# A change to a kernel

A Trainium2 kernel in Tile. Each change is traced through the code before it is run; then its result is given, and at the end why.

## The inputs

From the reference program:

~~~python
D_MODEL = 2048
BATCH = 1
SEQ = 256
DEPTH = 2
N_MIXERS = 2
N_S5 = (DEPTH + 1) // 2
N_CONV = DEPTH // 2
S5_GROUP = 16
S5_GROUPS = D_MODEL // S5_GROUP
S5_STATE = 64
S5_CHUNK = 128
DT_MIN = 1e-3
DT_MAX = 1e-1
CONV_WIDTH = 31
D_FF = ((8 * D_MODEL + 3 * 256 - 1) // (3 * 256)) * 256
ALPHA = (2 * DEPTH) ** 0.25
BETA = (8 * DEPTH) ** -0.25
LN_EPS = 1e-5
N_MOD = 6
kernel_name = 'hybrid_s5_conformer_conv_deepnorm_adaln'
_drawn_inputs = setup_inputs
def setup_inputs(seed: int = 0) -> dict:
    key = jax.random.key(seed)
    ks = jax.random.split(key, 24)
    f32 = jnp.float32
    D, G, P, I, F, W = D_MODEL, S5_GROUPS, S5_STATE, S5_GROUP, D_FF, CONV_WIDTH
    nrm = lambda k, shape, s: jax.random.normal(k, shape, f32) * s
    n_idx = jnp.arange(P, dtype=f32)
    return {
        'x': nrm(ks[0], (BATCH, SEQ, D), 1.0),
        'c': nrm(ks[1], (BATCH, D), 1.0),
        'ada_w': nrm(ks[2], (DEPTH, D, N_MOD * D), 0.1 * D ** -0.5),
        'ada_b': nrm(ks[3], (DEPTH, N_MOD * D), 0.01),
        'ln_g': 1.0 + nrm(ks[4], (DEPTH, 2, D), 0.01),
        'ln_b': nrm(ks[5], (DEPTH, 2, D), 0.01),
        's5_lam_re': -0.5 + nrm(ks[6], (N_S5, G, P), 0.01),
        's5_lam_im': math.pi * n_idx + nrm(ks[7], (N_S5, G, P), 0.01),
        's5_log_dt': jax.random.uniform(ks[8], (N_S5, G), f32, math.log(DT_MIN), math.log(DT_MAX)),
        's5_b_re': nrm(ks[9], (N_S5, G, P, I), (2 * I) ** -0.5),
        's5_b_im': nrm(ks[10], (N_S5, G, P, I), (2 * I) ** -0.5),
        's5_c_re': nrm(ks[11], (N_S5, G, I, P), (2 * P) ** -0.5),
        's5_c_im': nrm(ks[12], (N_S5, G, I, P), (2 * P) ** -0.5),
        's5_d': nrm(ks[13], (N_S5, D), 1.0),
        's5_w_glu': nrm(ks[14], (N_S5, D, 2 * D), BETA * D ** -0.5),
        'cv_w_pw1': nrm(ks[15], (N_CONV, D, 2 * D), D ** -0.5),
        'cv_w_dw': nrm(ks[16], (N_CONV, W, D), W ** -0.5),
        'cv_b_dw': nrm(ks[17], (N_CONV, D), 0.01),
        'cv_norm_g': 1.0 + nrm(ks[18], (N_CONV, D), 0.01),
        'cv_norm_b': nrm(ks[19], (N_CONV, D), 0.01),
        'cv_w_pw2': nrm(ks[20], (N_CONV, D, D), BETA * D ** -0.5),
        'ffn_w_gu': nrm(ks[21], (DEPTH, D, 2 * F), D ** -0.5),
        'ffn_w_down': nrm(ks[22], (DEPTH, F, D), BETA * F ** -0.5),
    }
def setup_inputs(seed=0):
    import zlib
    import numpy as np
    out = dict(_drawn_inputs(seed))
    spreads = {}
    factors = {'ada_b': 6.92,
     'ln_g': 2.769,
     'ln_b': 2.701,
     's5_lam_re': 64.0,
     's5_lam_im': 64.0,
     's5_log_dt': 64.0,
     's5_b_re': 64.0,
     's5_b_im': 64.0,
     's5_c_re': 64.0,
     's5_c_im': 64.0,
     'cv_b_dw': 8.0,
     'cv_norm_g': 64.0,
     'cv_norm_b': 64.0}
    for name, (base, spread) in spreads.items():
        noise = np.random.default_rng([zlib.crc32(name.encode()), seed]).standard_normal(out[name].shape)
        drawn = base * np.exp(spread * noise) if base else spread * noise
        out[name] = __import__('jax').numpy.asarray(drawn.astype(out[name].dtype))
    for name, factor in factors.items():
        out[name] = (out[name] * factor).astype(out[name].dtype)
    return out
~~~

## The kernel

This version passes the check below. Parts that the changes do not touch are left out, as marked.

~~~python
import math
from contextlib import ExitStack
import numpy as np
import concourse.bass as bass
import concourse.tile as tile
from concourse import mybir
from concourse.masks import make_identity
from concourse._compat import with_exitstack
F32 = mybir.dt.float32
F32R = mybir.dt.float32r
I32 = mybir.dt.int32
AF = mybir.ActivationFunctionType
ALU = mybir.AluOpType
ADD, SUB, MUL = ALU.add, ALU.subtract, ALU.mult
PSUM = bass.MemoryType.PSUM
P = 128
D = 2048
NCH = D // P
SEQ = 256
# ... lines 20 to 22 left out
CONV_G = 8
# ... lines 24 to 26 left out
EW = SEQ + 2
NS = 64
GI = 16
NPAIR = 64
# ... lines 31 to 34 left out
def _pi_pieces(bits, count):
    rest, pieces = math.pi / 2, []
    for _ in range(count):
# ... lines 38 to 40 left out
        pieces.append(p)
# ... lines 42 to 44 left out
class Ops:
    def __init__(self, nc, eng, pool, name="ops"):
        self.nc, self.e, self.pool, self.n, self.name = nc, eng, pool, 0, name
# ... lines 48 to 50 left out
        return self.pool.tile(list(shape), dtype, tag=self.name + tag if tag else name, name=name, bufs=bufs or 1)
    def ts(self, out, a, s1, op0, s2=None, op1=None):
        if op1 is None:
            self.e.tensor_scalar(out=out, in0=a, scalar1=s1, scalar2=None, op0=op0)
        else:
            self.e.tensor_scalar(out=out, in0=a, scalar1=s1, scalar2=s2, op0=op0, op1=op1)
# ... lines 57 to 63 stand in the diff
        u = self.tmp(k.shape, I32, tag="exp8")
        self.ts(u, t.bitcast(I32), 23, ALU.logical_shift_left)
        return u.bitcast(F32)
    def exp(self, out, x):
        sh = x.shape
        xc, kf, r, z, p = (self.tmp(sh, tag=f"exp{i}") for i in range(5))
        self.ts(xc, x, -150.0, ALU.max, 130.0, ALU.min)
        self.ts(kf, xc, 1.4426950408889634, MUL, MAGIC, ADD)
        self.ts(kf, kf, MAGIC, SUB)
        self.stt(r, kf, -0.693359375, xc, MUL, ADD)
        self.stt(r, kf, 2.12194440e-4, r, MUL, ADD)
        self.tt(z, r, r, MUL)
        self.ts(p, r, 1.9875691500e-4, MUL)
        for c in (1.3981999507e-3, 8.3334519073e-3, 4.1665795894e-2, 1.6666665459e-1):
            self.stt(p, p, c, r, ADD, MUL)
        self.stt(p, p, 5.0000001201e-1, z, ADD, MUL)
# ... lines 80 to 82 left out
        self.ts(k1, k1, MAGIC, SUB)
        self.tt(k2, kf, k1, SUB)
        self.stt(p, p, 1.0, self.pow2(k1), ADD, MUL)
        return self.tt(out, p, self.pow2(k2), MUL)
    def sincos(self, s_out, c_out, x):
        sh = x.shape
        m, kf, r, z, sp, cp = (self.tmp(sh) for _ in range(6))
# ... lines 90 to 126 left out
class S5:
    def __init__(self, tc, const, ident, psum, psum_tag, psum2):
        self.psum2 = psum2
        self.tc, self.nc, self.ident = tc, tc.nc, ident
        self.psum, self.ptag = psum, psum_tag
        self.keep_ctx, self.work_ctx, self.mats_ctx = ExitStack(), ExitStack(), ExitStack()
        self.keep = self.keep_ctx.enter_context(tc.tile_pool(name="s5keep", bufs=1))
        self.cm = self.keep.tile([P, 4, NPAIR, GI], F32, name="cm")
        self.sel = self.keep.tile([P, 4, 2, 32], F32, name="sel")
        for q in range(4):
            p = 2 * (q % 2) + q // 2
            self.nc.vector.tensor_copy(out=self.sel[:, q], in_=bc(ident[:, 32 * p:32 * p + 32], 1, 2))
        self.fold = self.keep.tile([P, 32], F32, name="fold")
        for q in range(1, 4):
            self.nc.gpsimd.tensor_tensor(
                out=self.fold, in0=ident[:, 0:32] if q == 1 else self.fold, in1=ident[:, 32 * q:32 * q + 32], op=ADD)
        self.ap = const.tile([P, 2, NPAIR], F32, name="ap")
        self.qm, self.tq = {}, {}
        w = self.mats_ctx.enter_context(tc.tile_pool(name="s5mats", bufs=1, side="right"))
        self.mb = [w.tile([P, 2, 4, 2, 2, GI], F32, name=f"mb{i}") for i in range(2)]
        self.mc = [w.tile([P, 6, 4, 2, GI], F32, name=f"mc{i}") for i in range(2)]
        self.lz = [w.tile([P, 2, 2, P], F32, name=f"lz{i}") for i in range(2)]
        self.bd = [w.tile([P, P], F32, name=f"bd{i}") for i in range(2)]
        self.dd = [w.tile([P, P], F32, name=f"dd{i}") for i in range(2)]
        self.rh = [w.tile([P, 4, 2, HALF], F32, name=f"rho{i}") for i in range(2)]
        for i in range(2):
            for m in (self.mb, self.mc, self.bd, self.rh):
                self.nc.gpsimd.memset(m[i], 0.0)
# ... lines 155 to 201 left out
    def prep(self, pp):
# ... lines 203 to 219 left out
        wt = keep.tile([P, 8, 2, NPAIR], F32, name="wt")
        self.wt, self.half = wt[:, 1:], wt[:, 0]
# ... lines 222 to 252 left out
    def matrices(self, q, engines):
        nc, keep = self.nc, self.keep
        sl = slice(16 * q, 16 * q + 16)
        _, cfr, cfi, ar, ai = (bc(self.par[:, i, sl], 2, GI) for i in range(5))
# ... lines 257 to 284 left out
    def double(self, t, w, j, xt, yt, npair, v):
        n = 1 << j
        src = t[:, :, :, 0:n]
        if n == 1:
            src, xs, ys = t[:, :, :, 0], xt[:, :, :, 0], yt[:, :, :, 0]
            f = [bc(w[:, r, :], 1, 2) for r in range(2)]
        else:
            xs, ys = xt[:, :, :, 0:n], yt[:, :, :, 0:n]
# ... lines 293 to 296 left out
        for out, a, b, op in parts:
            last = v.tensor_tensor(out=out, in0=a, in1=b, op=op)
        return last
    def tables(self, ct, behind=()):
# ... lines 301 to 303 left out
        lo = 4 * (ct % 4)
        order = ExitStack()
# ... lines 306 to 313 left out
        order = ExitStack()
# ... lines 315 to 334 left out
        nc.scalar.copy(out=self.lz[ct % 2].rearrange("p h r b -> p (h r b)"), in_=bb)
# ... lines 336 to 349 left out
        for r_, end in ((0, False), (1, True)):
# ... lines 351 to 413 left out
):
    nc = tc.nc
    const = ctx.enter_context(tc.tile_pool(name="const", bufs=1))
    rawp = ctx.enter_context(tc.tile_pool(name="raw", bufs=4))
# ... lines 418 to 446 left out
    s5 = S5(tc, const, ident, auxp, "aux", pin_ctx.enter_context(tc.tile_pool(name="pin", bufs=2, space=PSUM)))
# ... lines 448 to 455 left out
    X = const.tile([P, NCH, SEQ], F32, name="X")
    c_rep = const.tile([P, NCH, 32], F32, name="c_rep")
    mod1 = const.tile([P, 6, NCH], F32, name="mod1")
    h_all = const.tile([P, 2 * NCH * EW], F32R, name="h")
    c_act = const.tile([P, NCH], F32, name="c_act")
    nc.scalar.activation(out=c_act, in_=c_col, func=AF.Sigmoid)
    nc.vector.tensor_tensor(out=c_act, in0=c_act, in1=c_col, op=MUL)
    nc.vector.tensor_copy(out=c_rep, in_=bc(c_act, 2, 32))
    mod = [const.tile([P, 6, NCH], F32, name="mod0"), mod1]
# ... lines 465 to 472 stand in the diff
            eng.dma_start(r[:, :kn, at:at + n], src[k0 * P:(k0 + kn) * P, c0:c0 + n].rearrange("(k p) n -> p k n", p=P))
            at += n
        return r
    class Later:
        def __init__(self):
            self.now, self.todo = 0, []
        def put(self, units, fn):
            self.todo.append((self.now + units, fn))
        def tick(self):
# ... lines 482 to 484 left out
            for _, fn in due:
# ... lines 486 to 489 left out
    later, turning = Later(), Later()
    def queue_behind(instructions):
        st = ExitStack()
        for i in instructions:
            st.enter_context(tc.issue_after(i.ins))
# ... lines 495 to 505 stand in the diff
            if kk == NCH - 1:
                part = tp.tile([P, 528], F32, tag="adas", name="adas", bufs=1)[:, :512][:, :n]
                nc.scalar.copy(out=part, in_=acc)
            yield
        nb, ch = n // P, c0 // P
        tr = aux("adat")
        for b in range(nb):
            nc.tensor.transpose(tr[:, b * P:(b + 1) * P], part[:, b * P:(b + 1) * P], ident)
        sums = tr[:, 1:1 + nb]
        with queue_behind([s5.ready]):
            nc.vector.tensor_reduce(
                out=sums, in_=tr[:, :n].rearrange("p (b q r) -> p b q r", q=4, r=32)[:, :, :, 0], axis=mybir.AxisListType.X, op=ADD)
        nc.vector.scalar_tensor_tensor(
            out=mod[layer][:, j, ch:ch + nb], in0=sums, scalar=plus_one(j), in1=ab_col[layer][:, 16 * j + ch:16 * j + ch + nb], op0=ADD, op1=ADD)
    class AdaQueue:
        def __init__(self, parts):
            self.todo = [(l, j, b, k) for l, j, b in parts for k in range(NCH if b == 0 else NCH // 2)]
            self.credit = 0.0
            self.rate = 0.0
            self.hold = False
            self.due, self.behind = [], False
        def run(self, marks=()):
# ... lines 528 to 541 left out
        def step(self):
            if not self.todo:
                return lambda: None
            layer, j, b0, k = self.todo.pop(0)
            nb = 4 - b0
            rows, n = 4 // nb, 512 * nb
            r = rawp.tile([P, 4, 512], F32, tag="raw", name="rawa").rearrange("p a b -> p (a b)").rearrange("p (k n) -> p k n", n=n)
# ... lines 549 to 551 left out
        def add(self, layer, j, b0, k, r):
            nb = 4 - b0
            rows, n = 4 // nb, 512 * nb
            if k == 0:
                self.acc = sp_ada.tile([P, D], F32, tag="adaacc", name="adaacc")
            acc = self.acc[:, :n]
            for i in range(rows):
                kk = rows * k + i
                if kk == 0:
                    nc.vector.tensor_scalar(out=acc, in0=r[:, 0], scalar1=c_act[:, 0:1], scalar2=None, op0=MUL)
                else:
                    nc.vector.scalar_tensor_tensor(out=acc, in0=r[:, i], scalar=c_act[:, kk:kk + 1], in1=acc, op0=MUL, op1=ADD)
            if kk < NCH - 1:
                return
            h = 32 * nb
            def total():
                ps = auxp.tile([P, 512], F32, tag="ada", name="adar", bufs=1)
                for b in range(nb):
                    nc.tensor.matmul(ps[32 * b:32 * b + 32, :], ones[:, 0:32], acc[:, 512 * b:512 * b + 512], start=True, stop=True)
                part = tp.tile([P, 528], F32, tag="adas", name="adas", bufs=1)[:, :512]
                nc.scalar.copy(out=part[:h], in_=ps[:h])
                later.put(1, lambda: turned(part))
            def turned(part):
                tr = aux("adat")
                for b in range(4):
                    nc.tensor.transpose(tr[:, b * h:(b + 1) * h], part[:h, b * P:(b + 1) * P], ident[:h, :h])
                nc.vector.scalar_tensor_tensor(
                    out=mod[layer][:, j, 4 * b0:].rearrange("p (b c) -> p c b", c=4),
                    in0=tr[:, :4 * h].rearrange("p (c b r) -> p c b r", b=nb, r=32)[:, :, :, 0],
                    scalar=plus_one(j), in1=ab_col[layer][:, 16 * j + 4 * b0:16 * j + 16].rearrange("p (b c) -> p c b", c=4),
                    op0=ADD, op1=ADD)
            later.put(1, total)
    def inverse_std(v, y, hv, t):
# ... lines 585 to 588 left out
        v.stt(y, t, 1.5849, y, SUB, MUL)
        c = 1.5 ** 0.2
        v.tt(t, y, y, MUL)
        v.tt(t, t, hv, MUL)
        v.stt(hv, t, 5.0 * c ** 2 / 3.0, t, SUB, MUL)
# ... lines 594 to 600 stand in the diff
            for k in range(2):
                nc.tensor.matmul(b[:, :SEQ], ones_m, z[:, k], start=k == 0, stop=k == 1)
            self.shift = self.sp.tile([P, SEQ], F32, tag="lnshift", name="shift", bufs=1)
            nc.scalar.copy(out=self.shift, in_=b[:, :SEQ])
            self.move(z)
        def move(self, z):
            nc.vector.tensor_tensor(out=z, in0=z, in1=bc(self.shift, 1, z.shape[1]), op=SUB)
        def add(self, i, z):
            sq = self.sp.tile([P, 2, SEQ], F32, tag="lnsq", name="lnsq", bufs=2)
            if i == 7 and self.halves:
                self.tail = z, sq
                self.marks = [nc.scalar.activation(out=sq[:, k], in_=z[:, k], func=AF.Square) for k in range(2)]
                return
            nc.scalar.activation(out=sq, in_=z, func=AF.Square)
            s = self.s
            if i == 0:
                self.first = (z, sq)
                return
            a, b = self.first or (s[:, 0], s[:, 1])
            self.first = None
            nc.vector.tensor_tensor(out=s[:, 0], in0=a, in1=z, op=ADD)
            if i == 6 and self.halves:
                self.behind = [lambda: nc.vector.tensor_tensor(out=s[:, 1], in0=b, in1=sq, op=ADD),
                               lambda: nc.vector.tensor_tensor(out=s[:, :, 0], in0=s[:, :, 0], in1=s[:, :, 1], op=ADD)]
            elif i < 7:
                nc.vector.tensor_tensor(out=s[:, 1], in0=b, in1=sq, op=ADD)
            else:
                self.tail = [(64, sq[:, 0]), (64, sq[:, 1])]
# ... lines 629 to 633 left out
        def finish(self, fill=None):
            sp, s = self.sp, self.s
            b = aux("lnsum")
            for k in range(2):
                for q in range(4):
                    t = slice(64 * q, 64 * q + 64)
                    nc.tensor.matmul(b[32 * q:32 * q + 32, 0:P], ones[:, 0:32], s[:, :, k, t], start=k == 0, stop=False)
            for n, (o, a) in enumerate(self.tail):
                for q in range(4):
                    t = slice(64 * q, 64 * q + 64)
                    mm = nc.tensor.matmul(b[32 * q:32 * q + 32, o:o + 64], ones[:, 0:32], a[:, t], start=False, stop=n == len(self.tail) - 1)
            if fill:
                with queue_behind([mm]):
                    next(fill)
            t, hv = (sp.tile([P, 64], F32, tag=n, name=n, bufs=1) for n in ("lnt", "lnhv"))
            yr = sp.tile([P, 2, 64], F32, tag="lny", name="lny", bufs=1)
            y = yr[:, 0]
            v = Ops(nc, nc.vector, sp)
# ... lines 652 to 658 stand in the diff
                mm = nc.tensor.matmul(rv[:, :, 64 * q:64 * q + 64], row_of[:, q, :], yr, start=True, stop=True)
            if fill:
                with queue_behind([mm]):
                    next(fill)
            return r
    def normal(z, r):
        n = z.shape[1]
# ... lines 666 to 690 stand in the diff
            if not feed:
                later.tick()
                ada.tick()
# ... lines 694 to 700 stand in the diff
                if u == 0:
                    with queue_behind(w.marks):
                        feed.start()
                    next(feed.fill, None)
                    feed(0)
                later.tick()
                if u + 1 < len(units):
                    feed(u + 1)
            turning.tick()
            last = u == len(units) - 1
            if u in before:
                before[u]()
            for part in [(b,) for b in range(len(acc))] if last and not in_turn else (tuple(range(len(acc))),):
                order = [(w.hi, k, h) for k in range(kn) for h in range(2)] + [(w.lo, k, 0) for k in range(kn)]
                if last and in_turn:
# ... lines 716 to 721 stand in the diff
                    for bank in part:
                        if wide:
                            nc.tensor.matmul(
                                acc[bank].rearrange("p a b -> p (a b)"), x[:, bank * HALF:(bank + 1) * HALF], wt[:, k], start=first, stop=end)
                            continue
                        for i, m in enumerate(banks[bank]):
# ... lines 728 to 734 stand in the diff
        for k in range(2):
            for t in range(2):
                o = k * SEQ + t * HALF
                nc.tensor.transpose(b[:, o:o + HALF], u[t][:, c0 + k * P:c0 + (k + 1) * P], ident)
        then(b.rearrange("p (k n) -> p k n", n=SEQ))
    def split(src, hi, lo):
        a = nc.scalar.copy(out=hi, in_=src)
        return a, nc.vector.tensor_tensor(out=lo, in0=src, in1=hi.bitcast(F32), op=SUB)
    class Feed:
        def __init__(self, stats, make, fill):
            self.stats, self.make, self.fill = stats, make, fill
            self.marks = []
# ... lines 747 to 756 stand in the diff
        hg, hb = const2.tile([P, NCH], F32, name=name + "g"), const2.tile([P, NCH], F32, name=name + "b")
        nc.vector.tensor_tensor(out=hg, in0=g, in1=sc1, op=MUL)
        nc.vector.tensor_tensor(out=hb, in0=b, in1=sc1, op=MUL)
        nc.vector.tensor_tensor(out=hb, in0=hb, in1=sh, op=ADD)
        return hg, hb
    def scaled(name, v, f):
        t = const2.tile([P, NCH], F32, name=name)
        nc.vector.tensor_scalar(out=t, in0=v, scalar1=f, scalar2=None, op0=MUL)
        return t
    def affine(out_, in_, g, b):
        return nc.scalar.activation(out=out_, in_=in_, func=AF.Identity, scale=g, bias=b)
    class Entry:
        def __init__(self, sp, stats, raw, hg, hb, xg, xb):
            self.sp, self.stats, self.hg, self.hb, self.xg, self.xb = sp, stats, hg, hb, xg, xb
            raw = raw.rearrange("p (k a n) -> p k a n", a=2, n=EW)
            self.hi, self.lo = raw[:, :, 0], raw[:, :, 1]
            for j, v in enumerate((hg, hb)):
                nc.scalar.copy(out=self.hi[:, :, SEQ + j], in_=v)
                nc.vector.tensor_tensor(out=self.lo[:, :, SEQ + j], in0=v, in1=self.hi[:, :, SEQ + j].bitcast(F32), op=SUB)
        def split(self, i):
            for ch in (2 * i, 2 * i + 1):
                g, hi = self.hg[:, ch:ch + 1], self.hi[:, ch, 0:SEQ]
# ... lines 779 to 787 left out
        def make(self, u):
            for i in (2 * u, 2 * u + 1):
                s2 = slice(2 * i, 2 * i + 2)
                h = self.sp.tile([P, 2, SEQ], F32, tag="hf", name="hf", bufs=2)
                for k in range(2):
                    ch = 2 * i + k
                    affine(h[:, k], X[:, ch], self.hg[:, ch:ch + 1], self.hb[:, ch:ch + 1])
                last = split(h, hh[:, s2], hl[:, s2])
                later.put(9 + i, lambda i=i: self.back(i))
            return last
        def panel(self, wsrc, segs, ahead, wp, then):
            sp = self.sp
            acc = [accp.tile([P, 2, SEQ], F32, tag="acc", name="acc").rearrange("p a b -> p (a b)") for _ in range(2)]
            acc += [aux("acc"), auxp.tile([P, 512], F32, tag="ada", name="acc", bufs=1)]
            w = ready.pop(0)
            last = []
            for u in range(4):
                coming = Unit(wp, wsrc, 4 * u + 4, 4, segs) if u < 3 else None
                order = [(wt, k, xx) for wt, xx in ((w.hi, self.hi), (w.lo, self.hi), (w.hi, self.lo)) for k in range(4)]
# ... lines 807 to 832 left out
            def final():
                nonlocal last
                with queue_behind(newest.marks):
                    held_back[:] = last = self.make(3)
            def constants():
                held_back.clear()
                cols = sp.tile([P, 4, 2], F32, tag="ecol", name="ecol", bufs=1)
                ts = [sp.tile([P, 2, SEQ], F32, tag="sg", name="sg", bufs=2) for _ in range(2)]
                with queue_behind([*last, *newest.marks]):
# ... lines 842 to 846 left out
                then([(ts[m // 2][:, m % 2], cols[:, m, 1:2], ts[m // 2]) for m in range(4)])
            later.put(4, final)
            turning.put(4, constants)
    def entry_gated(a, b, sp):
        s = sp.tile([P, SEQ], F32, tag="h0", name="h0", bufs=1)
# ... lines 852 to 858 stand in the diff
            if stats and stats.behind:
                with queue_behind([done]):
                    stats.behind.pop(0)()
        if stats is None:
            return
        i, z = ch // 2, X[:, ch:ch + 2]
        if i == 0:
            later.put(1, lambda: stats.begin(z))
            later.put(1, lambda: stats.add(0, z))
            for p in range(1, 8):
# ... lines 869 to 874 stand in the diff
        segs = [(off, 256), (width + off, 256)]
        if entry:
            def from_entry(vs):
                for i in range(2):
                    entry_gated(vs[i], vs[2 + i], sp)
                then(vs[0][2])
            entry.panel(wsrc, segs, [(256, 256), (width + 256, 256)], kw["wp"], from_entry)
            ada.credit = -3.0
            return
        acc = gemm(wsrc, 0, NCH, segs, xh, banks=((0, 2), (1, 3)), wide=wide, **kw)
        t = sp.tile([P, 2, SEQ], F32, tag="sg", name="sg", bufs=2)
        for i, ab in enumerate(acc):
            nc.scalar.activation(out=t[:, i], in_=ab[:, 1], func=AF.Sigmoid)
            nc.vector.tensor_tensor(out=t[:, i], in0=ab[:, 0], in1=t[:, i], op=MUL)
        if wide:
            turning.put(2, lambda: turned([t[:, 0], t[:, 1]], 0, then))
        else:
            then(t)
    def add_later(ys, gt, ch, stats, sp):
        yt = [sp.tile([P, 2, SEQ], F32, tag="sg", name="yt", bufs=2).rearrange("p a b -> p (a b)") for _ in range(2)]
        nc.scalar.copy(out=yt[0], in_=ys[0].rearrange("p a b -> p (a b)"))
# ... lines 896 to 898 left out
    def gu_cols(f):
        return [(f * P, 256), (DFF + f * P, 256)]
    class Output:
        def __init__(self, sp, g):
            self.sp, self.g = sp, g
            self.banks, self.xg = {}, {}
        def start(self):
            raw = rawp.tile([P, 4, 512], F32, tag="raw", name="lng").rearrange("p a b -> p (a b)")[0:3]
# ... lines 907 to 917 left out
        def rows_hi_hi_lo(self, raw):
            gb, lo = self.gr, ident[0:3, 2:3]
            hi = self.sp.tile([3, 1], F32, tag="lom", name="lom", bufs=1)
# ... lines 921 to 926 left out
        def scale(self, i, tag):
# ... lines 928 to 934 left out
                    b = auxp.tile([P, 512], F32, tag="ada", name="out", bufs=1)
# ... lines 936 to 938 left out
                    b = accp.tile([P, 2, SEQ], F32, tag="acc", name="out").rearrange("p a b -> p (a b)")
# ... lines 940 to 948 left out
        def finish(self, stats):
# ... lines 950 to 953 left out
            with tc.manual_schedule(engines={mybir.EngineType.PE}):
                b = accp.tile([P, 2, SEQ], F32, tag="acc", name="lnsum").rearrange("p a b -> p (a b)")
# ... lines 956 to 961 left out
                hi = sp.tile([P, 2], F32R, tag="lnmh", name="lnmh", bufs=1)
# ... lines 963 to 988 left out
            made = None
            for n in (0, 1, 2, 3, 4, 5, 6, 7):
                t, q, cols = place(n)
                bk, o, std = self.bank(t, q), self.o[:, n], y[:, t:t + 1]
                with queue_behind([made] if made else []):
# ... lines 994 to 996 left out
                    else:
                        made = nc.vector.scalar_tensor_tensor(out=o, in0=bk, scalar=std, in1=self.b[:, cols], op0=MUL, op1=ADD)
# ... lines 999 to 1001 left out
    def ffn(layer, gt, stats, wp, sp, fp, entry, ahead=None, output=None, follow=None):
        f0, out = 0, None
        for part, nf in enumerate((24, 20)):
# ... lines 1005 to 1028 left out
            for q in range(4):
# ... lines 1030 to 1037 left out
                    acc = [accp.tile([P, 2, SEQ], F32, tag="acc", name="acc") for _ in range(2)]
                    alone = {"acc": acc + [aux("acc").rearrange("p (a b) -> p a b", b=SEQ)], "banks": ((0, 1), (2,), (3,)), "apart": True}
                ys = gemm(ffn_w_down[layer], f0, nf, [(512 * q, 512)], chunks(f2), wp, ahead=ahead if last else None, wide=not last, **alone)
                if alone:
                    ys = [ys[0], (ys[1][:, 0], ys[2][:, 0])]
# ... lines 1043 to 1053 left out
    hh, hl = h2[:, :, 0], h2[:, :, 1]
    xh = chunks(h2)
# ... lines 1056 to 1066 left out
        for _ in range(n):
# ... lines 1068 to 1082 left out
    for i, _ in enumerate(s5.turn_mats()):
# ... lines 1084 to 1088 left out
    for j, s5.ready in enumerate(s5.quarter(0, nc.vector)):
# ... lines 1090 to 1107 left out
        return nc.scalar.copy(out=hmod[:, :, :, sk], in_=b[:, 0:4 * n].rearrange("p (h j k) -> p h j k", h=2, j=2))
# ... lines 1109 to 1125 left out
    def gelu(ct, u, y):
        vv, uu = y, u.rearrange("p (t c) -> p t c", t=2)
        def first(behind):
            nc.scalar.activation(out=uu, in_=vv, func=AF.Square, scale=math.sqrt(0.044715))
        def second(behind):
# ... lines 1131 to 1133 left out
        def third(behind):
            g = w.tile([P, SEQ], F32, tag="gl", name="gl", bufs=1)
            with queue_behind(behind):
                last = nc.vector.tensor_tensor(out=g.rearrange("p (t c) -> p t c", t=2), in0=uu, in1=vv, op=MUL)
# ... lines 1138 to 1148 left out
    tabs, held, coming = {}, None, None
# ... lines 1150 to 1152 left out
    def start_dense():
        nonlocal const2, wp
        const2 = ctx.enter_context(tc.tile_pool(name="const2", bufs=1, reuse_waits="tile"))
        wp = mctx.enter_context(tc.tile_pool(name="w", bufs=2, reuse_waits="tile"))
# ... lines 1157 to 1167 left out
    with tc.manual_schedule(engines={mybir.EngineType.PE}):
# ... lines 1169 to 1171 left out
        coming = 0, u, s5.drive(0, uh)
        with queue_behind([s5.last]):
            s5.factors()
        for _ in mats:
            pass
        ada_units(plan[0])
        for ct in range(NCH - 1):
# ... lines 1179 to 1194 left out
            coming = ct + 1, u, s5.drive(ct + 1, uh)
# ... lines 1196 to 1210 left out
    accp = None
    def last_scan():
# ... lines 1213 to 1216 left out
        accp = ctx.enter_context(tc.tile_pool(name="acc", bufs=4, space=PSUM))
# ... lines 1218 to 1224 left out
    ada = AdaQueue([(0, 3, 2), (0, 4, 0), (0, 5, 0)] + [(1, j, 0) for j in range(5)] + [(1, 5, 2)])
# ... lines 1226 to 1261 left out
    with mctx:
        sp = mctx.enter_context(tc.tile_pool(name="s", bufs=1, reuse_waits="tile"))
        sp_ada = mctx.enter_context(tc.tile_pool(name="ada", bufs=1, reuse_waits="tile"))
        stats = Stats("ln00", sp)
        def enter(name, stats, i, k, raw, pairs):
            layer, j = (i, 3) if k == 0 else (i + 1, 0)
# ... lines 1268 to 1276 left out
        bank = auxp.tile([P, 512], F32, tag="ada", name="acc", bufs=1)
        first = {"acc": [b.rearrange("p (a b) -> p a b", b=SEQ) for b in (aux("acc"), bank)], "before": {1: last_scan, 2: lambda: held_back.append(s5.end), 3: s5_end}}
        wide_raws = ExitStack()
        for i in range(8):
            if i == 1:
                raws[:] = [rawp] * 2 + [wide_raws.enter_context(tc.tile_pool(name="raw6", bufs=4, reuse_waits="tile"))] * 4
            if i == 7:
                raws[:] = [rawp]
                wide_raws.close()
                fp = f0ctx.enter_context(tc.tile_pool(name="f0", bufs=1, reuse_waits="tile"))
                raw = entry_raw(fp)
                entry = enter("f0", stats, 0, 0, raw, 7)
            with ExitStack() as order:
                if i == 0:
                    order.enter_context(tc.manual_schedule(engines={mybir.EngineType.PE}))
                gated(s5_w_glu[0], 256 * i, D, sp, lambda t, i=i: residual(t, mod[0][:, 2], 2 * i, stats), wp=wp, wide=i < 7,
                      ahead=(ffn_w_gu[0], gu_cols(0)) if i == 7 else None, **(first if i == 0 else {}))
# ... lines 1294 to 1299 left out
        ada.hold = False
        entry.split(7)
        stats = Stats("ln01", sp)
        ada.rate, ada.behind = 0.77, True
# ... lines 1304 to 1307 left out
        cp = cvctx.enter_context(tc.tile_pool(name="cv", bufs=1, reuse_waits="tile"))
        V = cp.tile([P, NCH, SEQ], F32, name="V")
        LP = WIDTH - 1 + SEQ + 1
        LS = 4 * CONV_G - 4 + SEQ
# ... lines 1312 to 1318 left out
        cstats = Stats("cln", sp)
        ada.rate = 0.25
# ... lines 1321 to 1328 left out
        def taps_matrix(c):
            lw = cp.tile([P, 4, CONV_G, 32], F32, tag="lw", name="lw", bufs=3)
# ... lines 1331 to 1334 left out
        def conv_in(i, t):
# ... lines 1336 to 1341 left out
            vs = [cp.tile([P, 4, LS], F32, tag="vs", name="vs", bufs=3) for _ in range(1 if mine else 2)]
# ... lines 1343 to 1348 left out
            else:
                later.put(wait - 3, to_scratch)
                later.put(wait - 2, lambda: conv_copies(scr[i], vs))
            for k, v in enumerate(vs):
                lw = taps_matrix(ch + k)
                later.put(wait + k, lambda k=k, v=v, lw=lw: conv_out(ch + k, v, lw))
# ... lines 1355 to 1358 left out
            for m in range(0, WIDTH, n):
                js = list(range(m, min(m + n, WIDTH)))
                later.put(begin + m // n, lambda js=js: conv_taps(ch + 1, acc, z[1], js, 0, js[-1] == WIDTH - 1))
        def half(k, ahead=None):
            c = 14 + k
            acc = gemm(cv_w_pw1[0], 0, NCH, [(P * c, P), (D + P * c, P)], xh, wp, banks=((1,), (0,)), wide=False, step=8, ahead=ahead)
            s = sp.tile([P, 2, SEQ], F32, tag="sg", name="sg", bufs=2)[:, 0]
            z = pad[1][:, k]
            nc.scalar.activation(out=s, in_=acc[0][:, 0], func=AF.Sigmoid)
            nc.vector.tensor_tensor(
                out=z[:, WIDTH - 1:LP - 1].rearrange("p (c t) -> p t c", t=2), in0=acc[1][:, 0].rearrange("p (t c) -> p t c", t=2),
                in1=s.rearrange("p (t c) -> p t c", t=2), op=MUL)
            v, lw = cp.tile([P, 4, LS], F32, tag="vs", name="vs", bufs=3), taps_matrix(c)
            if k == 0:
                nc.sync.dma_start(scr[7][:, :1], pad[1][:, :1])
                later.put(1, lambda: conv_copies(scr[7], [v]))
            return z, v, lw
        def conv_end(first, second):
            (_, v0, lw0), (z, v1, lw1) = first, second
# ... lines 1378 to 1383 stand in the diff
            conv_taps(15, sums, z, list(range(V_FROM, WIDTH)), V_FROM, True)
            o, a, shift = V[:, 14].rearrange("p (t c) -> p c t", t=2), acc0.rearrange("p (c t) -> p c t", t=2), cstats.shift.rearrange("p (t c) -> p c t", t=2)
# ... lines 1386 to 1393 stand in the diff
            for j in js:
                a = sums[(j - begin) % 2]
                if j == begin:
                    nc.vector.tensor_scalar(out=a, in0=z[:, j:j + SEQ], scalar1=w[:, j:j + 1], scalar2=cb_col[:, ch:ch + 1], op0=MUL, op1=ADD)
                elif j == begin + 1 and ch == 3:
                    nc.vector.tensor_scalar(out=a, in0=z[:, j:j + SEQ], scalar1=w[:, j:j + 1], scalar2=None, op0=MUL)
                elif j == begin + 1:
                    shift = cstats.shift.rearrange("p (t c) -> p c t", t=2)
                    nc.vector.scalar_tensor_tensor(out=pairs(a), in0=pairs(z[:, j:j + SEQ]), scalar=w[:, j:j + 1], in1=shift, op0=MUL, op1=SUB)
# ... lines 1403 to 1406 left out
            if ch == 15:
                nc.vector.tensor_tensor(out=acc, in0=acc, in1=V[:, ch], op=ADD)
                return
            y = sp.tile([P, SEQ], F32, tag="h0", name="conv", bufs=1)
            nc.vector.tensor_tensor(out=y, in0=acc, in1=V[:, ch], op=ADD)
            o = V[:, ch].rearrange("p (t c) -> p c t", t=2)
# ... lines 1413 to 1425 left out
        def conv_spread(z, vs):
            for q in range(4):
                b = accp.tile([P, 2, SEQ], F32, tag="acc", name="spread").rearrange("p a b -> p (a b)")[:, :LS]
                for j in range(4):
                    nc.tensor.matmul(b[32 * j:32 * j + 32, :], ident[:, 32 * q:32 * q + 32], z[:, j:j + LS], start=True, stop=True)
                nc.scalar.copy(out=vs[:, q], in_=b)
        def conv_groups(acc, vs, lw, n, part=None):
            for g in part or range(n):
                for q in range(4):
                    nc.tensor.matmul(
                        acc[32 * q:32 * q + 32, :], lw[:, q, g, :], vs[:, q, 4 * g:4 * g + SEQ], start=g == 0, stop=g == n - 1)
        def conv_out(ch, vs, lw):
            acc = aux("conv")[:, :SEQ]
            conv_groups(acc, vs, lw, CONV_G)
            o, a = V[:, ch].rearrange("p (t c) -> p c t", t=2), acc.rearrange("p (c t) -> p c t", t=2)
            if ch < 2:
                nc.vector.tensor_scalar(out=o, in0=a, scalar1=cb_col[:, ch:ch + 1], scalar2=None, op0=ADD)
                if ch == 1:
                    later.put(1, lambda: cstats.begin(V[:, 0:2]))
                    later.put(1, lambda: cstats.add(0, V[:, 0:2]))
                return
            nc.vector.scalar_tensor_tensor(
                out=o, in0=a, scalar=cb_col[:, ch:ch + 1], in1=cstats.shift.rearrange("p (t c) -> p c t", t=2), op0=ADD, op1=SUB)
            there(ch)
        for i in range(7):
# ... lines 1451 to 1472 stand in the diff
            for k in range(2):
                ch = 2 * i + k
                gcol, bcol = cg_col[:, ch:ch + 1], cnb_col[:, ch:ch + 1]
                nc.scalar.activation(out=h[:, k], in_=V[:, ch], func=AF.Sigmoid, scale=gcol, bias=bcol)
                m1 = affine(V[:, ch], V[:, ch], gcol, bcol)
# ... lines 1478 to 1509 stand in the diff
                cvctx.close()
                fp = f1ctx.enter_context(tc.tile_pool(name="f1", bufs=1, reuse_waits="tile"))
        ada.hold = False
        stats = Stats("ln11", sp, halves=True)
        ada.rate = 0.5
        output = Output(sp, ln_gb(1, 1)[0])
        ffn(1, mod[1][:, 5], stats, wp, sp, fp, entry, output=output)
        output.finish(stats)
        f1ctx.close()
_INS = ["x", "c", "ada_w", "ada_b", "ln_g", "ln_b", "s5_lam_re", "s5_lam_im", "s5_log_dt", "s5_b_re", "s5_b_im",
        "s5_c_re", "s5_c_im", "s5_d", "s5_w_glu", "cv_w_pw1", "cv_w_dw", "cv_b_dw", "cv_norm_g", "cv_norm_b",
        "cv_w_pw2", "ffn_w_gu", "ffn_w_down"]
def kernel(**inputs):
# ... lines 1523 to 1526 left out
    for name in _INS:
        a = np.ascontiguousarray(inputs[name])
        arrays[f"in_{name}_dram"] = a
        args.append(nc.dram_tensor(f"in_{name}_dram", a.shape, mybir.dt.from_np(a.dtype), kind="ExternalInput").ap())
    args.append(nc.dram_tensor("out_0_dram", (1, SEQ, D), F32, kind="ExternalOutput").ap())
# ... lines 1532 to 1535 left out
~~~

## The check

Each version is built for the chip and then run in the instruction-level simulator with its race detector on. The run must end, and the outputs must be finite and agree with the reference within bounds. A version can fail by a data race, a semaphore race, a deadlock, NaN or inf, wrong values, a read of memory that it has not written, or a refusal by the build. The simulator fills memory that was never written with NaN and refuses most reads of bytes that still belong to an earlier tile. Tile gives a tile its slot at its first write; tiles of one tag take their slots in the order in which the code first writes them, while other ready work may be reordered; a deadlock over slots is found when the kernel is built.

## Change 1, to the kernel above

~~~diff
--- before.py
+++ after.py
@@ -57,7 +57,7 @@
     def tt(self, out, a, b, op):
         return self.e.tensor_tensor(out=out, in0=a, in1=b, op=op)
     def stt(self, out, a, s, b, op0, op1):
-        self.e.scalar_tensor_tensor(out=out, in0=a, scalar=s, in1=b, op0=op0, op1=op1)
+        return self.e.scalar_tensor_tensor(out=out, in0=a, scalar=s, in1=b, op0=op0, op1=op1)
     def pow2(self, k):
         t = self.tmp(k.shape, tag="exp7")
         self.ts(t, k, MAGIC + 127.0, ADD)
@@ -465,8 +465,9 @@
     raws = [rawp]
     def load_unit(src, k0, kn, segs, eng=nc.sync):
         r = raws[0].tile([P, 4, 512], F32, tag="raw", name="raw")
-        if kn > 4:
-            r = r.rearrange("p a b -> p (a b)").rearrange("p (k n) -> p k n", k=kn)
+        width = sum(n for _, n in segs)
+        if width != 512:
+            r = r.rearrange("p a b -> p (a b)").rearrange("p (k n) -> p k n", n=width)
         raws.append(raws.pop(0))
         at = 0
         for c0, n in segs:
@@ -495,11 +496,11 @@
         return st
     def plus_one(j):
         return 0.0 if j in (0, 3) else 1.0
-    def ada_block(layer, j, c0, n):
+    def ada_block(layer, j, c0, n, loads=()):
         acc = auxp.tile([P, 512], F32, tag="ada", name="ada", bufs=1)[:, :n]
         kn = 2048 // n
         for u in range(NCH // kn):
-            r = load_unit(ada_w[layer], kn * u, kn, [(j * D + c0, n)])
+            r = loads[u] if u < len(loads) else load_unit(ada_w[layer], kn * u, kn, [(j * D + c0, n)])
             for k in range(kn):
                 kk = kn * u + k
                 nc.tensor.matmul(acc[32 * (k % 4):32 * (k % 4) + 32, :], c_rep[:, kk, :], r[:, k, :], start=kk < 4, stop=kk >= NCH - 4)
@@ -594,7 +595,7 @@
         v.stt(y, hv, 1.25 * c ** 4, y, ADD, MUL)
     class Stats:
         def __init__(self, name, sp, halves=False):
-            self.sp, self.halves, self.behind = sp, halves, []
+            self.sp, self.halves, self.behind, self.then = sp, halves, [], None
             self.s = sp.tile([P, 2, 2, SEQ], F32, tag="lns", name=name + "_s", bufs=1)
         def begin(self, z):
             b = aux("shift")
@@ -652,7 +653,10 @@
             nc.scalar.activation(out=t, in_=b[:, 0:64], func=AF.Square, scale=math.sqrt(0.5) / D)
             v.stt(hv, b[:, 64:P], 0.5 / D, t, MUL, SUB)
             inverse_std(v, y, hv, t)
-            v.stt(yr[:, 1], b[:, 0:64], 1.0 / D, y, MUL, MUL)
+            end = v.stt(yr[:, 1], b[:, 0:64], 1.0 / D, y, MUL, MUL)
+            if self.then:
+                with queue_behind([end]):
+                    self.then()
             r = aux("lnrep")
             rv = r.rearrange("p (a t) -> p a t", t=SEQ)
             for q in range(4):
@@ -666,25 +670,36 @@
         nc.vector.tensor_tensor(out=z, in0=z, in1=bc(r[:, :SEQ], 1, n), op=MUL)
         return nc.vector.tensor_tensor(out=z, in0=z, in1=bc(r[:, SEQ:], 1, n), op=SUB)
     class Unit:
-        def __init__(self, wp, wsrc, k0, kn, segs, behind=()):
-            r = load_unit(wsrc, k0, kn, segs)
+        def __init__(self, wp, wsrc, k0, kn, segs, behind=(), raw=None):
+            r = load_unit(wsrc, k0, kn, segs) if raw is None else raw
             self.hi = wp.tile([P, 4, 512], F32R, tag="whi", name="whi")
             self.lo = wp.tile([P, 4, 512], F32R, tag="wlo", name="wlo")
+            width = sum(n for _, n in segs)
+            hi, lo = self.hi, self.lo
+            if width != 512:
+                self.hi, self.lo = (t.rearrange("p a b -> p (a b)").rearrange("p (k n) -> p k n", n=width) for t in (hi, lo))
+            if raw is not None:
+                self.raw = raw
+                return
+            if width != 512:
+                r = r.rearrange("p k n -> p (k n)").rearrange("p (a b) -> p a b", a=4)
             with queue_behind([*behind, *held_back]):
-                if kn > 4:
-                    r = r.rearrange("p k n -> p (k n)").rearrange("p (a b) -> p a b", a=4)
                 ks = slice(0, min(kn, 4))
-                m1 = nc.scalar.copy(out=self.hi[:, ks], in_=r[:, ks])
-                m2 = nc.vector.tensor_tensor(out=self.lo[:, ks], in0=r[:, ks], in1=self.hi[:, ks].bitcast(F32), op=SUB)
-            if kn > 4:
-                self.hi, self.lo = (t.rearrange("p a b -> p (a b)").rearrange("p (k n) -> p k n", k=kn) for t in (self.hi, self.lo))
+                m1 = nc.scalar.copy(out=hi[:, ks], in_=r[:, ks])
+                m2 = nc.vector.tensor_tensor(out=lo[:, ks], in0=r[:, ks], in1=hi[:, ks].bitcast(F32), op=SUB)
             self.marks = [m1, m2]
             nonlocal newest
             newest = self
+        def split_hi(self):
+            for k, r in enumerate(self.raw):
+                nc.scalar.copy(out=self.hi[:, k], in_=r)
+        def split_lo(self, k):
+            m = nc.vector.tensor_tensor(out=self.lo[:, k], in0=self.raw[k], in1=self.hi[:, k].bitcast(F32), op=SUB)
+            self.marks = [m, m]
     ready, held_back, newest = [], [], None
     def gemm(wsrc, k0, kch, segs, x2, wp, feed=None, ahead=None, banks=((0, 1), (2, 3)), before={}, acc=None, wide=True, apart=False, step=4):
         in_turn = acc is not None and not apart
-        acc = acc or [accp.tile([P, 2, SEQ], F32, tag="acc", name="acc") for _ in range(2)]
+        acc = acc or [accp.tile([P, 2, SEQ], F32, tag="acc", name="acc") for _ in range(len(banks))]
         units = list(range(0, kch, step))
         for u, u0 in enumerate(units):
             kn = min(step, kch - u0)
@@ -694,7 +709,7 @@
             if ready:
                 w = ready.pop(0)
             else:
-                w = Unit(wp, wsrc, k0 + u0, kn, segs, feed.marks if feed and u == 1 else ())
+                w = Unit(wp, wsrc, k0 + u0, kn, segs, feed.marks if feed else ())
             if not feed:
                 ada.run(w.marks[1:] if ada.behind else ())
             if feed:
@@ -716,6 +731,8 @@
                     order.sort(key=lambda o: o[1])
                 if feed:
                     order = [(wt, k, h) for wt, h in ((w.hi, 0), (w.lo, 0), (w.hi, 1)) for k in range(kn)]
+                    if u == 0:
+                        order = [(wt, k, 0) for k in range(kn) for wt in (w.hi, w.lo)] + [(w.hi, k, 1) for k in range(kn)]
                 for n, (wt, k, h) in enumerate(order):
                     x = x2(u0 + k)[:, h]
                     first, end = u == 0 and n == 0, last and n == len(order) - 1
@@ -728,7 +745,7 @@
                             nc.tensor.matmul(
                                 acc[bank][:, i], wt[:, k, m * P:(m + 1) * P], x, start=first and i == 0, stop=end and i == len(banks[bank]) - 1)
         if ahead:
-            ready.append(Unit(wp, ahead[0], 0, 4, ahead[1]))
+            ready.append(Unit(wp, ahead[0], 0, 2048 // sum(n for _, n in ahead[1]), ahead[1]))
         return acc
     def turned(u, c0, then):
         b = aux("turned")
@@ -747,10 +764,7 @@
         def start(self):
             self.r = self.stats.finish(self.fill)
         def __call__(self, u):
-            for i in (2 * u, 2 * u + 1):
-                marks = self.make(i, self.r)
-                if i == 1:
-                    self.marks = marks
+            self.marks = self.make(u, self.r)
     def chunks(t):
         return lambda k: t[:, k]
     def fold(name, g, b, sc1, sh):
@@ -852,7 +866,7 @@
         nc.vector.tensor_scalar(out=b[0], in0=b[0], scalar1=b[1], scalar2=None, op0=SUB)
         nc.scalar.activation(out=s, in_=b[0], func=AF.Sigmoid)
         nc.vector.scalar_tensor_tensor(out=a[0], in0=a[0], scalar=a[1], in1=s, op0=SUB, op1=MUL)
-    def residual(y, gt, ch, stats=None):
+    def residual(y, gt, ch, stats=None, soon=False):
         for k in range(2):
             done = nc.vector.scalar_tensor_tensor(
                 out=X[:, ch + k], in0=y[k] if type(y) is tuple else y[:, k], scalar=gt[:, ch + k:ch + k + 1], in1=X[:, ch + k], op0=MUL, op1=ADD)
@@ -869,6 +883,8 @@
                 later.put(1 if p == 1 else 2 + p % 2, lambda p=p: stats.move(X[:, 2 * p:2 * p + 2]))
         elif i == 1 and later.todo:
             later.put(1, lambda: stats.add(1, z))
+        elif soon:
+            later.put(i, lambda: stats.add(i, z))
         else:
             stats.add(i, z)
     def gated(wsrc, off, width, sp, then, entry=None, wide=True, **kw):
@@ -1378,6 +1394,7 @@
             acc0, acc1 = (aux("conv")[:, :SEQ] for _ in range(2))
             conv_groups(acc0, v0, lw0, CONV_G, range(2))
             conv_spread(z, v1)
+            coming.split_hi()
             conv_groups(acc0, v0, lw0, CONV_G, range(2, CONV_G))
             conv_groups(acc1, v1, lw1, V_FROM // 4)
             sums = cp.tile([P, SEQ], F32, tag="vacc", name="vacc", bufs=2)
@@ -1386,8 +1403,9 @@
             nc.vector.scalar_tensor_tensor(out=o, in0=a, scalar=cb_col[:, 14:15], in1=shift, op0=ADD, op1=SUB)
             cstats.last(0, V[:, 14])
             o, a, b = V[:, 15].rearrange("p (t c) -> p c t", t=2), *(x.rearrange("p (c t) -> p c t", t=2) for x in (acc1, sums))
-            nc.vector.tensor_tensor(out=o, in0=a, in1=b, op=ADD)
+            made = nc.vector.tensor_tensor(out=o, in0=a, in1=b, op=ADD)
             cstats.last(1, V[:, 15])
+            return made
         def conv_taps(ch, acc, z, js, begin, last):
             w, sums = taps[ch], (acc, V[:, ch])
             pairs = lambda x: x.rearrange("p (c t) -> p c t", t=2)
@@ -1451,22 +1469,33 @@
             ada.hold = i > 5
             gated(cv_w_pw1[0], 256 * i, D, sp, lambda t, i=i: conv_in(i, t), entry if i == 0 else None, wp=wp)
         first = half(0)
-        second = half(1, (cv_w_pw2[0], [(0, 512)]))
+        second = half(1, (cv_w_pw2[0], [(0, 1024)]))
+        loads = [load_unit(ada_w[1], 4 * u, 4, [(5 * D, 512)]) for u in range(4)]
         later.flush()
+        spare = [cp.tile([P, 4, CONV_G, 32], F32, tag="lw", name="raw2", bufs=3).rearrange("p a b c -> p (a b c)"),
+                 cp.tile([P, 4, LS], F32, tag="vs", name="raw2", bufs=3).rearrange("p a b -> p (a b)")[:, :1024]]
+        for k, t in enumerate(spare):
+            nc.sync.dma_start(t, cv_w_pw2[0][(2 + k) * P:(3 + k) * P, 0:1024])
+        coming = Unit(wp, None, 2, 2, [(0, 1024)], raw=spare)
+        ready.append(coming)
         with tc.manual_schedule(engines={mybir.EngineType.PE}):
-            conv_end(first, second)
+            made = conv_end(first, second)
+        with queue_behind([made]):
+            coming.split_lo(0)
+        cstats.then = lambda: coming.split_lo(1)
         def swish(i, r):
             s2 = slice(2 * i, 2 * i + 2)
-            if i == 0:
+            if i < 2:
                 h = sp.tile([P, 2, SEQ], F32, tag="hf", name="hf", bufs=2)
-                for ch in range(2):
+                for k in range(2):
+                    ch = 2 * i + k
                     gcol, bcol = cg_col[:, ch:ch + 1], cnb_col[:, ch:ch + 1]
                     normal(V[:, ch:ch + 1], r)
-                    m1 = nc.scalar.activation(out=h[:, ch], in_=V[:, ch], func=AF.Sigmoid, scale=gcol, bias=bcol)
+                    m1 = nc.scalar.activation(out=h[:, k], in_=V[:, ch], func=AF.Sigmoid, scale=gcol, bias=bcol)
                     nc.vector.tensor_scalar(out=V[:, ch], in0=V[:, ch], scalar1=gcol, scalar2=bcol, op0=MUL, op1=ADD)
-                    nc.vector.tensor_tensor(out=h[:, ch], in0=h[:, ch], in1=V[:, ch], op=MUL)
-                    m2 = nc.vector.tensor_copy(out=hh[:, ch], in_=h[:, ch])
-                    nc.vector.tensor_tensor(out=hl[:, ch], in0=h[:, ch], in1=hh[:, ch].bitcast(F32), op=SUB)
+                    nc.vector.tensor_tensor(out=h[:, k], in0=h[:, k], in1=V[:, ch], op=MUL)
+                    m2 = nc.vector.tensor_copy(out=hh[:, ch], in_=h[:, k])
+                    nc.vector.tensor_tensor(out=hl[:, ch], in0=h[:, k], in1=hh[:, ch].bitcast(F32), op=SUB)
                 return m1, m2
             normal(V[:, s2], r)
             h = sp.tile([P, 2, SEQ], F32, tag="hf", name="hf", bufs=2)
@@ -1478,32 +1507,35 @@
             nc.vector.tensor_tensor(out=h, in0=h, in1=V[:, s2], op=MUL)
             return split(h, hh[:, s2], hl[:, s2])
         def fill():
-            blocks = [ada_block(1, 5, 0, 512), ada_block(1, 5, 512, 512)]
+            blocks = [ada_block(1, 5, 0, 512, loads), ada_block(1, 5, 512, 512)]
             units = [b for b in blocks for _ in range(4)]
             for n in (3, 2):
                 for _ in range(n):
                     next(units.pop(0))
                 yield
-            for i, b in enumerate(units + blocks):
-                later.put(1 + i, lambda b=b: next(b, None))
+            later.put(2, lambda: next(blocks[0], None))
+            for i, b in enumerate(units + blocks[1:]):
+                later.put(4 + i, lambda b=b: next(b, None))
         feed = Feed(cstats, swish, fill())
         ada.hold = False
         ada.finish(1, 2)
         stats = Stats("ln10", sp)
-        ada.rate = 0.6
+        ada.rate = 0.9
         f1ctx = ExitStack()
-        for q in range(4):
+        for q in (0, 2, 3):
             if q == 3:
                 ada.hold = True
                 raw = entry_raw(fp)
                 entry = enter("f1", stats, 1, 0, raw, 6)
-            wide = q in (1, 2)
-            ys = gemm(cv_w_pw2[0], 0, NCH, [(512 * q, 512)], xh, wp, feed if q == 0 else None,
-                      ahead=(ffn_w_gu[1], gu_cols(0)) if q == 3 else None, wide=wide)
+            wide = q == 2
+            kw = {"feed": feed, "banks": ((0, 1), (2, 3), (4, 5), (6, 7)), "step": 2} if q == 0 else {}
+            ys = gemm(cv_w_pw2[0], 0, NCH, [(512 * q, 512 if q else 1024)], xh, wp,
+                      ahead=(ffn_w_gu[1], gu_cols(0)) if q == 3 else None, wide=wide, **kw)
             if wide:
                 add_later(ys, mod[1][:, 2], 4 * q, stats, sp)
-            for i in range(0 if wide else 2):
-                residual(ys[i], mod[1][:, 2], 4 * q + 2 * i, stats)
+                continue
+            for i, y in enumerate(ys):
+                residual(y, mod[1][:, 2], 4 * q + 2 * i, stats, q == 0 and i > 1)
                 if q == 3:
                     entry.split(6 + i)
             if q == 0:
~~~

### Trace

1. The diff, hunk by hunk.
- `stt` returns its instruction.
- `load_unit` reshapes the raw tile (tag `raw`, 2048 elements per partition) by `width` instead of by `kn`.
- `ada_block` may take preloaded raw tiles.
- `Stats` gains `then`, called in `finish` after `yr[:, 1]` is written.
- `Unit` gains `raw`, and views `whi`/`wlo` by width; `split_hi` and `split_lo` are new.
- `gemm` takes `len(banks)` accumulators, puts every fed unit that it builds itself behind `feed.marks`, and changes the first fed order. The `ahead` unit gets `2048 // width` chunks.
- `Feed` calls `make` once per unit.
- `residual` gains `soon`.
- `conv_end` calls `coming.split_hi()` and returns an instruction.
- After `half(1)`: 1024 columns ahead, four `loads`, and spare raws in tags `lw` and `vs`.
- `swish` treats i < 2 per channel; `fill` is re-timed.
- q = 0 becomes a 1024-column, four-bank product with step 2, and q = 1 is dropped.

2. `load_unit` shapes. Width 512 keeps [P, 4, 512]. `half` has segments of 128 + 128, so width 256 and `k` = 8, as `kn > 4` gave before. The new ahead unit has segs `[(0, 1024)]`, width 1024, `k` = 2; the DMA writes `r[:, :2, 0:1024]`, all 2048 elements. The raw side is fully written.

3. `Unit` for the ahead load: `2048 // 1024` gives kn = 2. `hi, lo = self.hi, self.lo` keeps the [P, 4, 512] tiles, while `self.hi` becomes a [P, 2, 1024] view. As width is not 512, `r` is turned back to [P, 4, 512]. Then comes `ks = slice(0, min(kn, 4))`. Does this still cover the whole tile? With kn = 8 (`half`) it is 0:4, all 2048 elements. With kn = 4 and width 512 it is 0:4. With kn = 2 and width 1024 it is 0:2 of 512-element rows, that is elements 0 to 1023 of 2048.
So `nc.scalar.copy(out=hi[:, ks], in_=r[:, ks])` and the subtraction into `lo[:, ks]` write only chunk k = 0. Chunk k = 1, elements 1024 to 2047, is written by neither.

4. Is chunk 1 read? For q = 0, `step` is 2, so unit u = 0 has kn = 2 and pops the ahead unit from `ready`. Its order is `[(wt, k, 0) for k in range(kn) for wt in (w.hi, w.lo)] + [(w.hi, k, 1) ...]`, which holds (w.hi, 1, 0). The matmul takes `wt[:, k, m * P:(m + 1) * P]` with m from 0 to 7, thus elements 1024 to 2047 of `whi`. Does some other line fill them? `split_hi` and `split_lo` belong to the raw unit only, and the constructor shows no further write. The read stands, on every schedule.

5. Which bytes are there? `wp` is a two-buffer pool, and tag `whi` has been cycled through by all earlier gemms. The new tile takes a slot that an earlier unit used, and its upper half still holds that earlier tile's bytes. This is a read the simulator refuses. The same happens for units u = 2 to 7, built with `kn = min(2, ...)`.

6. The raw unit, u = 1. `spare[0]` is [P, 4·8·32] = 1024 elements. `spare[1]` has LS = 4·8 − 4 + 256 = 284, 4·284 = 1136 elements, cut to 1024. Both are DMA-loaded from rows 256 to 511. `split_hi` writes `self.hi[:, 0]` and `[:, 1]` of the 1024-wide view, all 2048 elements. `split_lo(0)` and `split_lo(1)` fill `lo`; the second runs from `cstats.then` in `feed.start()`, traced before u = 1's matmuls. This unit is complete.
The name `coming` is set before `conv_end` is called, so the closure finds the unit. Each `half` takes one `lw` and one `vs`, and the spares take the third slot of three.

7. Banks. `len(banks)` is 4, and `accp` has `bufs=4`. `acc[bank][:, i]` with `banks` (0,1) to (6,7) covers m = 0 to 7 in four banks. In each bank `start=first and i == 0` is set on its first matmul only. The PSUM rule of the Trainium skill is that `first_mm` clears the whole bank's bits over the written quadrants and that later groups overwrite where bits are clear; the i = 1 half therefore overwrites at its first write and accumulates afterwards. `conv_spread`'s four `acc` tiles are all copied out to `vs` before these. The bank use holds.

8. Feed. `make(u)` covers chunks 2u and 2u + 1, matching `x2(u0 + k)` with u0 = 2u. feed(u + 1) is called before unit u + 1's matmuls. The marks are a ScalarE and a VectorE instruction, both already traced when unit u is built, so the edges point backwards.

9. The raw pool. `loads` takes four of four slots until `ada_block` reads them. `ada.finish(1, 2)` lies between; its body is left out, so whether it wants a raw slot cannot be told. The printed lines show no cycle: the readers of `loads` depend on no later raw tile.

10. `residual` with q = 0 covers channels 0 to 7 for i = 0 to 3, and q = 2 and 3 continue at 8 and 12. With `soon` only the statistics are deferred, not the PSUM read, so the accumulators are released for q = 2.

11. Weighing. The half-split of every 1024-wide unit is certain and met at u = 0's k = 1 matmul, the first wide product. It would also spoil the values, but a refused stale read comes before any comparison. No printed line shows an earlier build refusal or deadlock. The forecast is a read of bytes that the new `whi` tile never received.

Verdict before the run: it reads memory that it has not written, or goes out of bounds (chance of passing: 4 in 100).

### Result

The version read memory that it had not written, or went out of bounds.

~~~text
RuntimeError: Attempt to read data for sbuf tensor whi_11938 (id: 1230) accessed memory that's potentially conflicting with
  - whi_11748 (line 675, id: 1223)
~~~

## Trying a fix

Step 3 found it, and step 5 the refusal: `whi_11938` is read where `whi_11748` left its bytes, since `ks` counts 1024-wide chunks as 512-wide rows. A repair can turn `kn` chunks of `width` into 512-element rows; this one line serves every non-raw unit.

~~~diff
--- before.py
+++ after.py
@@ -685,5 +685,5 @@
                 r = r.rearrange("p k n -> p (k n)").rearrange("p (a b) -> p a b", a=4)
             with queue_behind([*behind, *held_back]):
-                ks = slice(0, min(kn, 4))
+                ks = slice(0, kn * width // 512)
                 m1 = nc.scalar.copy(out=hi[:, ks], in_=r[:, ks])
                 m2 = nc.vector.tensor_tensor(out=lo[:, ks], in0=r[:, ks], in1=hi[:, ks].bitcast(F32), op=SUB)
~~~

The row count becomes 4 for 2 chunks of 1024, for 8 of 256 and for 4 of 512, so both `hi` and `lo` are fully written; a short 512-wide unit still writes only `kn` rows. No tile or instruction is added. What remains is a fault hidden so far: the re-timed `fill`, or the spare tiles. The printed lines show none, so a pass is likely. Chance of passing: 83 in 100.

The patched version passed the check.

The run confirms that widening `ks` closes the fault, and that no further fault stops this version; it was not run on a chip. The patch cures it: it adds no wait, gives up no part of the change, and needs no second place, since `split_hi` and `split_lo` already index the wide views. The doubts about `fill` and the spare tiles were settled only together, so no hunk is proven alone.

## Why change 1 failed

The deciding rule comes from the stated check: most reads of bytes that still belong to an earlier tile are refused, and this one was.

Before the change, the widths protected `min(kn, 4)`: a full unit was 4 chunks of 512 or 8 of 256, and 0:4 covered either.

A chip would be harmed as well: by the code, the matmuls would multiply by an earlier unit's leftover weights and give wrong sums (not run).

The trace in hindsight. The forecast was right, and for the right cause. Steps 3, 4 and 5 decided it, and all three hold: the slice, the matmul on k = 1 that reads past it, and the slot's earlier owner. That this matmul is the refused reader is likely, as the message prints no instruction.

The recounts hold: 4·8·32 = 1024, LS = 284, 4·284 = 1136, and four banks for m = 0 to 7.

Step 11 says too much with "every 1024-wide unit": the raw unit at u = 1 is 1024 wide too, and `split_hi` and `split_lo` write all of it, as step 6 found.

Step 9 left the body of `ada.finish` open. The patched version differs from the failing one only in the `ks` line, so its pass settles, for the check, the doubts about raw slots, banks, marks and the spare tiles.

To carry over. When a change adds a new width to a tile that is written through one view and read through another, multiply out the elements that the write slice covers for each width and compare them with the elements that the readers index.
